# A change to a kernel

A Trainium2 kernel in Tile. Each change is traced through the code before it is run; then its result is given, and at the end why.

## The inputs

From the reference program:

~~~python
D_MODEL = 1024
BATCH = 1
SEQ = 256
DEPTH = 2
GRID_W = 64
CTX_LEN = 256
HEAD_DIM = 64
ROPE_BASE = 10000.0
RMS_EPS = 1e-6
GLA_HEADS = 4
GLA_DK = 32
GLA_DV = 64
GLA_LR = 16
GLA_NORMALIZER = 16.0
GLA_CHUNK = 64
DIFF_HEADS = 4
DIFF_HD = 64
DIFF_QB = 128
NA_HEADS = 4
NA_HD = 64
WIN_R = 8
WIN_C = 16
GLA_QK = GLA_HEADS * GLA_DK
GLA_V = GLA_HEADS * GLA_DV
DIFF_QK = DIFF_HEADS * 2 * DIFF_HD
DIFF_V = DIFF_HEADS * 2 * DIFF_HD
NA_W = NA_HEADS * NA_HD
MIX_WIDTH = GLA_V + DIFF_V + NA_W
IN_NAMES = ('gq', 'gk', 'gv', 'gg', 'gdf', 'gdb', 'dq', 'dk', 'dv', 'nq', 'nk', 'nv')
IN_SIZES = (GLA_QK, GLA_QK, GLA_V, GLA_V, GLA_LR, GLA_LR, DIFF_QK, DIFF_QK, DIFF_V, NA_W, NA_W, NA_W)
IN_COLS = sum(IN_SIZES)
FFN_DENSE = 2816
N_EXPERTS = 8
TOP_K = 2
FFN_EXPERT = 3584
N_DENSE = (DEPTH + 1) // 2
N_MOE = DEPTH // 2
kernel_name = 'hymba_gla_diff_natten_moe_prefix_dit'
_drawn_inputs = setup_inputs
def setup_inputs(seed: int = 0) -> dict:
    key = jax.random.key(seed)
    ks = jax.random.split(key, 24)
    f32 = jnp.float32
    nrm = lambda k, shape, s: jax.random.normal(k, shape, f32) * s
    D = D_MODEL
    return {
        'x': nrm(ks[0], (BATCH, SEQ, D), 1.0),
        'c': nrm(ks[1], (BATCH, D), 1.0),
        'ctx': nrm(ks[2], (BATCH, CTX_LEN, D), 1.0),
        'c_ctx': nrm(ks[3], (D,), 1.0),
        'w_mod': nrm(ks[4], (DEPTH, D, 6 * D), 0.5 * D ** -0.5),
        'b_mod': nrm(ks[5], (DEPTH, 6 * D), 0.01),
        'g_norm1': 1.0 + nrm(ks[6], (DEPTH, D), 0.1),
        'g_norm2': 1.0 + nrm(ks[7], (DEPTH, D), 0.1),
        'w_in': nrm(ks[8], (DEPTH, D, IN_COLS), D ** -0.5),
        'gla_w_dec_up': nrm(ks[9], (DEPTH, 2, GLA_LR, GLA_QK), GLA_LR ** -0.5),
        'gla_b_dec': nrm(ks[10], (DEPTH, 2, GLA_QK), 0.1),
        'gla_g_norm': 1.0 + nrm(ks[11], (DEPTH, GLA_DV), 0.1),
        'diff_lambda': nrm(ks[12], (DEPTH, 4, DIFF_HD), 0.1),
        'diff_g_norm': 1.0 + nrm(ks[13], (DEPTH, 2 * DIFF_HD), 0.1),
        'na_rpb': nrm(ks[14], (DEPTH, NA_HEADS, 2 * WIN_R - 1, 2 * WIN_C - 1), 0.1),
        'w_out': nrm(ks[15], (DEPTH, MIX_WIDTH, D), MIX_WIDTH ** -0.5),
        'w_ffn_gate': nrm(ks[16], (N_DENSE, D, FFN_DENSE), D ** -0.5),
        'w_ffn_up': nrm(ks[17], (N_DENSE, D, FFN_DENSE), D ** -0.5),
        'w_ffn_down': nrm(ks[18], (N_DENSE, FFN_DENSE, D), FFN_DENSE ** -0.5),
        'w_router': nrm(ks[19], (N_MOE, D, N_EXPERTS), D ** -0.5),
        'w_moe_gate': nrm(ks[20], (N_MOE, N_EXPERTS, D, FFN_EXPERT), D ** -0.5),
        'w_moe_up': nrm(ks[21], (N_MOE, N_EXPERTS, D, FFN_EXPERT), D ** -0.5),
        'w_moe_down': nrm(ks[22], (N_MOE, N_EXPERTS, FFN_EXPERT, D), FFN_EXPERT ** -0.5),
        'g_final': 1.0 + nrm(ks[23], (D,), 0.1),
    }
def setup_inputs(seed=0):
    import zlib
    import numpy as np
    out = dict(_drawn_inputs(seed))
    spreads = {}
    factors = {'b_mod': 3.014,
     'gla_b_dec': 6.884,
     'gla_g_norm': 3.104,
     'diff_lambda': 4.234,
     'na_rpb': 33.234}
    for name, (base, spread) in spreads.items():
        noise = np.random.default_rng([zlib.crc32(name.encode()), seed]).standard_normal(out[name].shape)
        drawn = base * np.exp(spread * noise) if base else spread * noise
        out[name] = __import__('jax').numpy.asarray(drawn.astype(out[name].dtype))
    for name, factor in factors.items():
        out[name] = (out[name] * factor).astype(out[name].dtype)
    return out
~~~

## The kernel

This version passes the check below. Parts that the changes do not touch are left out, as marked.

~~~python
import math
from contextlib import ExitStack
import numpy as np
import concourse.bass as bass
import concourse.tile as tile
from concourse import mybir
from concourse.bass import ds, ts
from concourse.masks import make_identity
from concourse._compat import with_exitstack
F32 = mybir.dt.float32
F32R = mybir.dt.float32r
U32 = mybir.dt.uint32
I32 = mybir.dt.int32
AF = mybir.ActivationFunctionType
ALU = mybir.AluOpType
AX = mybir.AxisListType
PSUM = bass.MemoryType.PSUM
P = 128
D = 1024
KD = 8
NL = 256
NT = 512
FD = 2816
FE = 3584
NE = 8
EPS = 1e-6
PRI = 1
FILLS = "21011010111002110010110011100|11|11100021101|00|2101101110212121110|2".split("|")
PF = (1, 3)
NBIG = 4
FB = 896
FK = FB // 128
CAPS = [P] * NBIG + [P // 2] * (NE - NBIG)
LN_EXP = "natural_log_exp_and_others"
C_GQ, C_GV, C_GD, C_DQ, C_DK, C_DV, C_NQ, C_NK, C_NV = 0, 256, 768, 800, 1312, 1824, 2336, 2592, 2848
TAB = {}
TAB_N = 0
# ... lines 38 to 41 left out
TAB_C = TAB["triu"][0]
TAB_D = TAB["scF"][0] - TAB_C
def host_consts():
    t = np.zeros((P, TAB_N), np.float32)
    def put(name, v):
        o, n = TAB[name]
        t[:, o:o + n] = np.asarray(v, np.float32).reshape(-1, n)
# ... lines 49 to 75 left out
    same = (p[:, None] // 64) == (p[None, :] // 64)
# ... lines 77 to 84 left out
):
    nc = tc.nc
    act = nc.scalar.activation
    tt = nc.vector.tensor_tensor
# ... lines 89 to 91 left out
    def f32(ap):
        return ap.bitcast(F32)
    const = ctx.enter_context(tc.tile_pool(name="const", bufs=1))
    ident = const.tile([P, P], F32, name="ident")
    make_identity(nc, ident)
    ones = const.tile([P, P], F32, name="ones")
    nc.vector.memset(ones, 1.0)
    eps_t = const.tile([P, 1], F32, name="eps_t")
    nc.vector.memset(eps_t, EPS)
    res = ctx.enter_context(tc.tile_pool(name="res", bufs=1))
    xT = res.tile([P, KD, NT], F32, name="xT")
    vT = const.tile([P, 2, P], F32, name="vT")
    modT = [const.tile([P, 48, 2], F32, name=f"modT{l}") for l in range(2)]
    Sz = const.tile([P, KD, 32], F32, name="Sz")
    nc.gpsimd.memset(Sz, 0.0)
    big = ExitStack()
    wk = big.enter_context(tc.tile_pool(name="wk", bufs=2))
    hp = big.enter_context(tc.tile_pool(name="hp", bufs=1))
    wp = big.enter_context(tc.tile_pool(name="wp", bufs=2))
    pmm = big.enter_context(tc.tile_pool(name="pmm", bufs=2, space=PSUM))
    ptp = big.enter_context(tc.tile_pool(name="ptp", bufs=2, space=PSUM))
    psc = big.enter_context(tc.tile_pool(name="psc", bufs=4, space=PSUM))
    def tmp(name):
        return wk.tile([P, 512], F32, tag="t", name=name, bufs=8)
    def bank(pool, name):
        return pool.tile([P, 512], F32, tag="b", name=name)
    def load_w(dram, kk, n):
        w32 = wp.tile([P, 2048], F32, tag="w32", name="w32", bufs=3)
        wh = wp.tile([P, 2048], F32R, tag="wh", name="wh", bufs=2)
        wl = wp.tile([P, 2048], F32R, tag="wl", name="wl", bufs=2)
        m = kk * n
        with tc.high_priority(offset=PRI):
            nc.sync.dma_start(w32[:, :m].rearrange("p (k n) -> p k n", n=n), dram)
            act(wh[:, :m], w32[:, :m], AF.Copy)
            tt(wl[:, :m], w32[:, :m], f32(wh[:, :m]), ALU.subtract)
        return (wh[:, :m].rearrange("p (k n) -> p k n", n=n),
                wl[:, :m].rearrange("p (k n) -> p k n", n=n))
    def mm3(ps, stat, mov, first, last):
        (sh, sl), (mh, ml) = stat, mov
        mm(ps, lhsT=sh, rhs=mh, start=first, stop=False)
        mm(ps, lhsT=sh, rhs=ml, start=False, stop=False)
        mm(ps, lhsT=sl, rhs=mh, start=False, stop=last)
# ... lines 134 to 149 left out
    sp = sps.enter_context(tc.tile_pool(name="sp", bufs=14))
    xld = []
    for t in range(4):
        xld.append(sp.tile([P, D], F32, tag="ld", name="xld"))
        nc.sync.dma_start(xld[t], (x if t < 2 else ctxt)[0, (t % 2) * P:(t % 2) * P + P, :])
    ssq0 = const.tile([P, 4], F32, name="ssq0")
    for t in range(4):
        jk = wp.tile([P, 1024], F32, tag="wmod", name="sqj", bufs=3)
# ... lines 158 to 176 left out
    sc_e = const.tile([P, 16], F32, name="sc_e")
# ... lines 178 to 182 left out
    def mod_finish(l, c0, ps, n):
        row = tmp("mrow")
        act(row[:, :n], ps[:, :n], AF.Copy)
        pt = bank(ptp, "ptmod")
        nq = n // P
        for q in range(nq):
            nc.tensor.transpose(pt[:, q * P:(q + 1) * P], row[:, q * P:(q + 1) * P], ident)
        mt = modT[l][:, c0 // P:c0 // P + nq, :]
        nc.vector.reduce_sum(mt, pt[:, :n].rearrange("p (q g s) -> p q s g", g=4, s=32)[:, :, 0:2, :], axis=AX.X)
        tt(mt, mt, bmT[l][:, c0 // P:c0 // P + nq].unsqueeze(2).to_broadcast([P, nq, 2]), ALU.add)
    def mod_cols(l, c0, n, pool=None):
        ps = bank(psc, "psmod")
        for k0 in (0, 4):
            if pool:
                w32 = pool.tile([P, D], F32, tag="ld", name="wmod0")
            else:
                w32 = wp.tile([P, 1024], F32, tag="wmod", name="wmod", bufs=3)
# ... lines 200 to 206 left out
    Amod = const.tile([P, 2, 2, KD, 2], F32, name="Amod")
    def make_A(l, n, ks=(0, 2, 4, 6)):
        g = (g1T if n == 0 else g2T)[l]
        o = 8 if n == 0 else 32
        for k in ks:
            a = Amod[:, l, n, k:k + 2]
            nc.vector.tensor_scalar_add(a, modT[l][:, o + k:o + k + 2, :], 1.0)
            tt(a, a, g[:, k:k + 2].unsqueeze(2).to_broadcast([P, 2, 2]), ALU.mult)
    def sumsq(acc, k, W):
        sq = tmp("sq")
        dst = acc[0] if k == 0 else sq
        act(dst[:, :W], xT[:, k, :W], AF.Square)
        if k == KD - 1:
            acc.append(sq)
        elif k:
            tt(acc[0][:, :W], acc[0][:, :W], sq[:, :W], ALU.add)
    def norm_rstd(acc, W):
        ps = bank(psc, "psn")
        for i in range(2):
            mm(ps[:, :W], lhsT=ones, rhs=acc[i][:, :W], start=i == 0, stop=i == 1)
        r = tmp("rstd")
        act(r[:, :W], ps[:, :W], AF.Ln, bias=eps_t, scale=1.0 / D)
        act(r[:, :W], r[:, :W], AF.Exp, scale=-0.5)
        return r
    def h_tiles():
        return (hp.tile([P, KD, NT], F32R, tag="hH", name="hH"),
                hp.tile([P, KD, NT], F32R, tag="hL", name="hL"))
    def norm_mod(l, n, r, W, h, ks=range(KD)):
        hH, hL = h
        o = 0 if n == 0 else 24
        for k in ks:
            t = tmp("nt")
            for s in range(W // NL):
                cs = slice(s * NL, s * NL + NL)
                sh = modT[l][:, o + k, s:s + 1]
                stt(t[:, cs], xT[:, k, cs], Amod[:, l, n, k, s:s + 1], r[:, cs], op0=ALU.mult, op1=ALU.mult)
                act(hH[:, k, cs], t[:, cs], AF.Identity, bias=sh)
                stt(hL[:, k, cs], t[:, cs], sh, f32(hH[:, k, cs]), op0=ALU.add, op1=ALU.subtract)
    def tb(name, src=None, base=0):
        o, n = TAB[name]
        return (src if src is not None else tab)[:, o - base:o - base + n]
    flip = [0]
    def copy_bal(dst, src, scale=None):
        flip[0] ^= 1
        if flip[0]:
            act(dst, src, AF.Copy, scale=1.0 if scale is None else scale)
        elif scale is None:
            nc.vector.tensor_copy(dst, src)
        else:
            nc.vector.tensor_scalar_mul(dst, src, scale)
    def win(l, c0, n):
        return w_in[l, :, c0:c0 + n].rearrange("(k p) n -> p k n", p=P)
    class FirstProj:
        def __init__(self, l, W):
            self.l, self.W = l, W
        def load(self):
            g32 = tmp("g32")[:, :256]
            g = wk.tile([P, 512], F32R, tag="t", name="gdw", bufs=8)
            nc.sync.dma_start(g32.rearrange("p (k n) -> p k n", n=32), win(self.l, C_GD, 32))
            gv = g.rearrange("p (k s n) -> p k s n", s=2, n=32)
            g3 = g32.rearrange("p (k n) -> p k n", n=32)
            act(gv[:, :, 0], g3, AF.Copy)
            tt(gv[:, :, 1], g3, f32(gv[:, :, 0]), ALU.subtract)
            self.ws = [g.rearrange("p (k n) -> p k n", n=64), load_w(win(self.l, C_GQ, 256), KD, 256)]
            self.ps = [bank(psc, "psp"), bank(pmm, "psp"), bank(pmm, "psp")]
        def load_v(self):
            self.wv = load_w(win(self.l, C_GV, 256), KD, 256)
        def run(self, h, ks):
            for k in ks:
                for j in range(2):
                    mm(self.ps[0][:64, :], lhsT=self.ws[0][:, k, :], rhs=h[j][:, k, :], start=k == 0 and j == 0, stop=k == KD - 1 and j == 1)
                for i, wc in ((1, self.W), (2, NT)):
                    m0, w = (i - 1) * P, self.ws[1]
                    mm3(self.ps[i][:, :wc], (w[0][:, k, m0:m0 + P], w[1][:, k, m0:m0 + P]),
                        (h[0][:, k, :wc], h[1][:, k, :wc]), k == 0, k == KD - 1)
        def out(self, dsts):
            for i, (d, n) in enumerate(zip(dsts, (64, P, P))):
                copy_bal(d[:n], self.ps[i][:n, :d.shape[1]])
# ... lines 285 to 303 left out
    def proj_tok(l, h, c0, ncols, tiles, dst, w0=None):
        hH, hL = h
        for b0 in range(0, ncols, 256):
            w = w0 or load_w(win(l, c0 + b0, 256), KD, 256)
            for t in tiles:
                ps = bank(pmm, "psq")
                for k in range(KD):
                    mm3(ps[:, :256], (hH[:, k, t * P:(t + 1) * P], hL[:, k, t * P:(t + 1) * P]),
                        (w[0][:, k, :], w[1][:, k, :]), k == 0, k == KD - 1)
                copy_bal(dst[:, t, b0:b0 + 256], ps[:, :256])
    def gla(l, h, fp, gqk, gv, gg, qdt, kit, stl, fill):
        full = l == 0
        QW = NT if full else NL
# ... lines 317 to 343 left out
        for d in range(2):
# ... lines 345 to 361 left out
            dec = wk.tile([P, 8], F32, tag="gdec", name="gdec")
# ... lines 363 to 384 left out
            S = None
            st = {}
            us = {}
            for tp in ((2, 0) if d == 0 else (2, 0)):
# ... lines 389 to 399 left out
                for n in order:
# ... lines 401 to 411 left out
                    S = Sn
# ... lines 413 to 416 left out
        for t in qt:
            parts = []
            for d in range(2):
# ... lines 420 to 424 left out
                am = (wk.tile([P, 512], F32, tag="att", name="gat", bufs=4) if d == 0 else tmp("gatb")).rearrange("p (h n) -> p h n", n=P)
# ... lines 426 to 432 left out
        for t in qt:
# ... lines 434 to 448 left out
            ss = wk.tile([P, 4], F32, tag="gss", name="gss")
# ... lines 450 to 458 left out
    def gla_mix(l, gg, mixH, mixL):
        for t in range(4 if l == 0 else 2):
            pt = bank(ptp, "pto")
            for j in range(2):
                nc.tensor.transpose(pt[:, j * P:(j + 1) * P], gg[:, t, j * P:(j + 1) * P], ident)
            pv = pt[:, :256].rearrange("p (j n) -> p j n", n=P)
            cs = slice(t * P, (t + 1) * P)
            act(mixH[:, 0:2, cs], pv, AF.Copy, scale=ggT[l])
            stt(mixL[:, 0:2, cs], pv, ggT[l], f32(mixH[:, 0:2, cs]), op0=ALU.mult, op1=ALU.subtract)
    def softmax_rows(ps, W, nsum, pe, col):
        mx = wk.tile([P, 1], F32, tag="mx", name="mx", bufs=6)
        nc.vector.tensor_reduce(mx, ps[:, :W], axis=AX.X, op=ALU.max, negate=True)
        act(pe[:, :W], ps[:, :W], AF.Exp, bias=mx, accum_out=nsum[:, col:col + 1])
    def transpose_keys(dst, qi, src, nk):
        pt = bank(ptp, "ptp")
        for kc in range(nk):
            nc.tensor.transpose(pt[:, kc * P:(kc + 1) * P], src[:, kc * P:(kc + 1) * P], ident)
        for j in range(0, nk, 2):
            copy_bal(dst[j // 2][:, :, qi * P:(qi + 1) * P],
                     pt[:, j * P:(j + 2) * P].rearrange("p (k n) -> p k n", n=P))
    def scores(name, q, k, W, q0, k0):
        ps = [bank(psc, name) for _ in range(2)]
        for m in range(2):
            r = slice(64 * m, 64 * m + 64)
            mm(ps[m][:, :W], lhsT=q[r, q0:q0 + P], rhs=k[r, k0:k0 + W], start=True, stop=True)
        return ps
    def rope(z, h0):
        pr = bank(psc, "psr")
        for j in range(2):
            mm(pr[:, j * NL:(j + 1) * NL], lhsT=tb("rot"), rhs=z[:, h0 + j, :NL], start=True, stop=True)
        t1 = tmp("rt1").rearrange("p (j n) -> p j n", n=NL)
        t2 = tmp("rt2").rearrange("p (j n) -> p j n", n=NL)
        tt(t1, z[:, h0:h0 + 2, :NL], tb("cos").unsqueeze(1).to_broadcast([P, 2, NL]), ALU.mult)
        tt(t2, pr.rearrange("p (j n) -> p j n", n=NL), tb("sin").unsqueeze(1).to_broadcast([P, 2, NL]), ALU.mult)
        tt(z[:, h0:h0 + 2, :NL], t1, t2, ALU.add)
    def diff(l, dq, dk, dv, heads, fill):
        for h in heads:
            for s in range(2 if l == 0 else 1):
                k0 = 0 if s == 0 else NL
                W = NT - k0
                nk = W // P
                aT = [wk.tile([P, 512], F32, tag="att", name="aT", bufs=4).rearrange("p (k n) -> p k n", n=NL)
                      for _ in range(nk // 2)]
                for qi in range(2):
                    pe = []
                    sm = wk.tile([P, 2], F32, tag="sm", name="sm", bufs=4)
# ... lines 505 to 527 left out
    def na_bias_load(l):
        nb = zp.tile([P, 2, 4, 4, 64], F32, tag="z5", name="nbias")
        base = rpb[l]
        for qi in range(2):
            for rr in range(2):
                for h in range(4):
                    src = bass.AP(base.tensor, base.offset + h * 465 + (4 + 2 * qi + rr) * 31 - 48,
                                  [[1, 64], [31, 4], [1, 64]])
                    nc.gpsimd.dma_start(nb[64 * rr:64 * rr + 64, qi, h], src)
        return nb
    def na_bias_mask(nb):
        nmask = tmp("nmask")
        nc.scalar.dma_start(nmask, k_tab[:, TAB["namask"][0]:TAB["namask"][0] + 512])
        bias = []
        for qi in range(2):
            bv = nb[:, qi].rearrange("p h r c -> p h (r c)")
            stt(bv, bv, 1.0, nmask[:, qi * NL:(qi + 1) * NL].unsqueeze(1).to_broadcast([P, 4, NL]),
                op0=ALU.mult, op1=ALU.add)
            bias.append(bv)
        return bias
    def na(l, nq, nk_, nv, bias, fill):
        began = False
        for s in range(2 if l == 0 else 1):
            k0 = 0 if s == 0 else NL
            W = NT - k0
            nk = W // P
            for hp_ in range(2):
                aTs = [[wk.tile([P, 512], F32, tag="att", name="nT", bufs=4).rearrange("p (k n) -> p k n", n=NL)
                        for _ in range(nk // 2)] for _ in range(2)]
                for qi in range(2):
                    ps2 = scores("psn_", nq[:, hp_], nk_[:, hp_], W, s * NL + qi * P, k0)
                    for hh in range(2):
# ... lines 560 to 562 left out
                        sm = wk.tile([P, 2], F32, tag="sm", name="smn", bufs=4)
# ... lines 564 to 579 left out
    def residual(ps, l, g0, m, W):
        for s in range(W // NL):
            cs = slice(s * NL, s * NL + NL)
            stt(xT[:, m, cs], ps[:, cs], modT[l][:, g0 + m, s:s + 1], xT[:, m, cs], op0=ALU.mult, op1=ALU.add)
    def mixer(l, h, fp, fill):
        nonlocal zp
        W = NT if l == 0 else NL
        zs = ExitStack()
        zr = ExitStack()
        zp = zs.enter_context(tc.tile_pool(name="zp", bufs=1, reuse_waits="tile"))
        zq = zr.enter_context(tc.tile_pool(name="zq", bufs=1, side="right", reuse_waits="tile"))
        gqk = zp.tile([P, W + NT], F32, tag="z0", name="gqk")
        gv = zp.tile([P, 4, 256], F32, tag="z1", name="gv")
        gg = zp.tile([P, W // P, 256], F32, tag="z2", name="gg")
        dq = zp.tile([P, 4, W], F32, tag="dq", name="dq")
        qdt = zp.tile([P, 2, W], F32, tag="z3", name="qdt")
        st0 = zp.tile([P, 7, 256], F32, tag="z5", name="st0")
        dk = zq.tile([P, 4, NT], F32, tag="dk", name="dk")
        dv = zq.tile([P, 4, NT], F32, tag="dv", name="dv")
        kit = zq.tile([P, 2, W], F32, tag="z4", name="kit")
        st1 = zq.tile([P, 7 if l == 0 else 6, 256], F32, tag="z6", name="st1")
# ... lines 601 to 617 left out
        nq = zp.tile([P, 2, W], F32, tag="z0", name="nq")
        nk_ = zp.tile([P, 2, NT], F32, tag="z3", name="nk")
        nv = zp.tile([P, 4, 256], F32, tag="z1", name="nv")
# ... lines 621 to 628 left out
        mH = hp.tile([P, KD, NT], F32R, tag="hH", name="mH")
        mL = hp.tile([P, KD, NT], F32R, tag="hL", name="mL")
        def split(ks):
            for k in ks:
                sv = dq[:, k - 2, :W] if k < 6 else nq[:, k - 6, :W]
                act(mH[:, k, :W], sv, AF.Copy)
                tt(mL[:, k, :W], sv, f32(mH[:, k, :W]), ALU.subtract)
# ... lines 636 to 656 left out
    def ffn(h, fill):
        hH, hL = h
        fs = ExitStack()
        fp = fs.enter_context(tc.tile_pool(name="fp", bufs=12))
        acc = None
        for f0, f1 in ((0, 12), (12, 22)):
            gs = []
            for fb in range(f0, f1, 2):
                wg = load_w(wf_g[0, :, fb * P:(fb + 2) * P].rearrange("(k p) n -> p k n", p=P), KD, 256)
                wu = load_w(wf_u[0, :, fb * P:(fb + 2) * P].rearrange("(k p) n -> p k n", p=P), KD, 256)
                for fi in range(2):
# ... lines 668 to 676 left out
                    gh = fp.tile([P, NT], F32R, tag="gh", name="gh")
                    gl = fp.tile([P, NT], F32R, tag="gl", name="gl")
# ... lines 679 to 696 left out
    def filler(todo, plan):
        plan = list(plan)
        def fill():
            for _ in range(int(plan.pop(0)) if plan else 0):
                if todo:
                    todo.pop(0)()
        return fill
    def pool(name, bufs=1, **kw):
        return ctx.enter_context(tc.tile_pool(name=name, bufs=bufs, reuse_waits="tile", **kw))
# ... lines 706 to 709 left out
    def open_ring():
        nonlocal mr32, wr, tab2
        mr32 = pool("mr32", 1, side="right")
        wr = mr32.tile([P, KD, 32], F32, name="wr")
        nc.gpsimd.memset(wr, 0.0)
        nc.gpsimd.dma_start(wr[:, :, 0:NE], w_router[0].rearrange("(k p) e -> p k e", p=P))
        tab2 = mr32.tile([P, TAB_D], F32, name="tab2")
        nc.gpsimd.dma_start(tab2, k_tab[:, TAB_C:TAB_C + TAB_D])
    def ring_tile(nm):
        return mr32.tile([P, 2048], F32, tag=nm, name="e32")
    def convert(i, w32, dram, kk, n, pl):
        wh = pl.tile([P, 2048], F32R, tag="wh", name="eh")
        wl = pl.tile([P, 2048], F32R, tag="wl", name="el")
# ... lines 723 to 738 left out
    def prefetch(i):
        nonlocal mpr
        if i == 0:
            mpr = pool("mpr", 2, side="right")
        ready[i] = convert(i, ring_tile(f"r{i}"), wm_g[0, 0, i * 512:(i + 1) * 512, 0:512].rearrange("(k p) n -> p k n", p=P), 4, 512, mpr)
# ... lines 744 to 751 left out
    def start_mods(k0):
        mod_cols(0, P * k0, 256, sp)
        mod_cols(0, D + P * k0, 256, sp)
# ... lines 755 to 766 left out
    lamc = const.tile([P, 2], F32, name="lamc")
# ... lines 768 to 770 left out
    lsum = const.tile([P, 4], F32, name="lsum")
# ... lines 772 to 777 left out
    gdl = const.tile([P, 2], F32, name="gdl")
# ... lines 779 to 781 left out
    tabp = big.enter_context(tc.tile_pool(name="tabp", bufs=1))
    tab = tabp.tile([P, TAB_C], F32, name="tab")
    nc.sync.dma_start(tab, k_tab[:, 0:TAB_C])
    mskF = tabp.tile([P, 2, P], U32, name="mskF")
    nc.sync.dma_start(mskF, k_mask)
    todo = [lambda j=j: mod_cols(0, 256 * j, 256) for j in range(8, 24)]
    todo += [lambda j=j: mod_cols(1, 256 * j, 256) for j in range(24)]
    acc = mixer(0, h, fp, filler(todo, FILLS[0]))
    make_A(0, 1)
# ... lines 791 to 796 left out
    acc = ffn(h, filler(todo, FILLS[2]))
    tc.keep_in_program_order(nc.scalar.preload_act_table_set(LN_EXP))
    make_A(1, 0)
    fill = filler(todo, FILLS[3])
# ... lines 801 to 820 left out
    mp = pool("mp")
    mpc = pool("mpc")
    mp2 = pool("mp2")
    mpw = pool("mpw")
    mp3 = pool("mp3")
    pgu = pool("pgu", 1, space=PSUM)
    pdn = pool("pdn", 1, space=PSUM)
    pmt = pool("pmt", 2, space=PSUM)
    slots = {"w": lambda: mpw.tile([P, 2048], F32, tag="w32", name="e32"),
             "c": lambda: mpc.tile([P, 2048], F32, tag="w32", name="e32"),
             "xh": lambda: mp.tile([P, 2048], F32, tag="xeH0", name="e32"),
             "xl": lambda: mp.tile([P, 2048], F32, tag="xeL0", name="e32"),
             "xt": lambda: mp2.tile([P, 2048], F32, tag="xtk", name="e32"),
             "y": lambda: mp2.tile([P, 2048], F32, tag="y", name="e32"),
             "xc": lambda: xT[:, :, NL:NT]}
    first = ["r0", "r1", "r2", "w", "c", "r0", "r1", "xh", "xl", "xt", "y", "r2", "xc"]
    ring = ["w", "c", "r0", "r1", "xh", "xl", "xt", "y", "r2", "xc"]
    until = {"xc": 36, "xt": 42, "y": 42, "xh": 62, "xl": 62}
    htH = mp.tile([P, 2, D], F32R, name="htH")
    htL = mp.tile([P, 2, D], F32R, name="htL")
    S = mp.tile([P, 2, NE, P], F32R, name="S")
    gates = mp.tile([P, 2, NE], F32, name="gates")
    posm = mp.tile([P, 2, NE], F32, name="posm")
    lg = mp.tile([P, 2, NE], F32, name="lg")
    sel = mp.tile([P, 2, NE], F32, name="sel")
    sc1 = mp.tile([P, 4], F32, name="sc1")
    cnt = mp.tile([P, NE], F32, name="cnt")
    posp = mp.tile([P, 2, NE], F32, name="posp")
    gatp = mp.tile([P, 2, NE], F32, name="gatp")
    perm = mp.tile([P, NE, NE], F32, name="perm")
    base = mp.tile([P, NE], F32, name="base")
    ordi = mp.tile([P, NE], I32, name="ordi")
    cnti = mp.tile([P, 1], I32, name="cnti")
    ssq = mp.tile([P, 2], F32, name="ssq")
    rank = mp2.tile([P, 2, NE, 2, NE], F32, name="rank")
    lgT = mp2.tile([P, NL], F32, name="lgT")
    plg = bank(pmt, "plg")
    for k in range(KD):
        g = 32 * (k % 4)
        mm(plg[g:g + 32, :NL], lhsT=wr[:, k, :], rhs=xT[:, k, NL:NT], start=k < 4, stop=k >= 4, skip_group_check=True)
    act(lgT, plg[:, :NL], AF.Copy)
    plt = bank(pmt, "plt")
    for t in range(2):
        nc.tensor.transpose(plt[:, t * P:(t + 1) * P], lgT[:, t * P:(t + 1) * P], ident)
    hts = []
    hpt = []
    for q in range(2):
        for t in range(2):
            if q == 0:
                hpt.append(pgu.tile([P, 2, 512], F32, tag="pg" if t == 0 else "pu", name="pht"))
            pt = hpt[t][:, q]
            for k in range(4):
                nc.tensor.transpose(pt[:, k * P:(k + 1) * P], xT[:, 4 * q + k, NL + t * P:NL + (t + 1) * P], ident)
            hts.append((t, slice(q * 512, (q + 1) * 512), pt))
    nc.vector.reduce_sum(lg, plt[:, 0:2 * P].rearrange("p (t g s) -> p t s g", g=4, s=32)[:, :, 0:NE, :], axis=AX.X)
    a0 = lg.unsqueeze(2).to_broadcast([P, 2, NE, NE])
# ... lines 877 to 883 left out
    def split_h(i0, n):
        for t, cs, pt in hts[i0:i0 + n]:
            tc.keep_in_program_order(act(htH[:, t, cs], pt, AF.Copy))
            tc.keep_in_program_order(tt(htL[:, t, cs], pt, f32(htH[:, t, cs]), ALU.subtract))
    split_h(0, 1)
    ppos = bank(pmt, "ppos")
    mm(ppos[:, 0:16], lhsT=tb("triu", tab2, TAB_C), rhs=sel.rearrange("p t e -> p (t e)"), start=True, stop=False,
       skip_group_check=True)
    mm(ppos[:, 8:16], lhsT=ones, rhs=sel[:, 0, :], start=False, stop=True, skip_group_check=True)
    stt(posm, ppos[:, 0:16].rearrange("p (t e) -> p t e", e=NE), 1.0, sel, op0=ALU.add, op1=ALU.mult)
    def onehots(e0, n, pos):
        return tt(S[:, :, e0:e0 + n, :], tb("iota", tab2, TAB_C).rearrange("p (a b n) -> p a b n", a=1, b=1).to_broadcast([P, 2, n, P]),
           pos[:, :, e0:e0 + n].unsqueeze(3).to_broadcast([P, 2, n, P]), ALU.is_equal)
    def onehots_twice():
        n = NE - NBIG
        it = tb("iota", tab2, TAB_C)[:, 0:P // 2].rearrange("p (a b n) -> p a b n", a=1, b=1).to_broadcast([P, n, 2, P // 2])
        for t in range(2):
            tt(S[:, t, NBIG:NE, :].rearrange("p e (d n) -> p e d n", d=2), it,
               posp[:, t, NBIG:NE].rearrange("p (e a b) -> p e a b", a=1, b=1).to_broadcast([P, n, 2, P // 2]), ALU.is_equal)
    tc.keep_in_program_order(onehots(0, 1, posm))
    split_h(1, 3)
    nc.vector.reduce_max(sc1[:, 0:2], lg, axis=AX.X)
# ... lines 906 to 911 left out
    xtk = mp2.tile([P, 2, D], F32, tag="xtk", name="xtk")
    ga2b, y32, gfb, ga2s = xT[:, 0:4, NL:NT], xT[:, 4:8, NL:NT], xT[:, 0:4, 0:NL], xT[:, 6:8, 0:NL]
    def part(ap, o):
        return ap[:, 2 * o:2 * o + 2]
    def half(ap):
        return ap.rearrange("p (a n) -> p a n", n=NL)
    def order_experts():
# ... lines 919 to 922 left out
        key = mp.tile([P, NE], F32, name="key")
        nc.vector.tensor_copy(key, cnt)
        nc.vector.memset(key[:, 0:1], 2.0 * NL)
        rk = mp.tile([P, NE, 2, NE], F32, name="rk")
# ... lines 927 to 931 left out
        rank1 = mp.tile([P, NE], F32, name="rank1")
# ... lines 933 to 936 left out
        for src, dst in ((posm, posp), (gates, gatp)):
            w = mp.tile([P, 2, NE, NE], F32, tag="pw", name="pw")
# ... lines 939 to 941 left out
    def order_index():
        i8 = tb("iota", tab2, TAB_C)[:, 0:NE]
        capr = tb("cap", tab2, TAB_C)
        w = mp.tile([P, 2, NE, NE], F32, tag="pw", name="pw")
        o = mp.tile([P, NE], F32, name="o")
# ... lines 947 to 952 left out
        over = mp.tile([P, NE], F32, name="over")
        tt(over, cnt, base, ALU.subtract)
        ov = mp.tile([P, 1], F32, name="ov")
# ... lines 956 to 959 left out
    def load_order():
        for p in range(1, NE):
            which[p] = nc.values_load(ordi[0:1, p:p + 1], engines=(mybir.EngineType.SP,), min_val=0, max_val=NE - 1)
    def add_x():
        for t in range(2):
            for q in range(2):
                pt = bank(pmt, "pxt")
                for k in range(4):
                    nc.tensor.transpose(pt[:, k * P:(k + 1) * P], xT[:, 4 * q + k, t * P:(t + 1) * P], ident)
                cs = slice(q * 512, (q + 1) * 512)
                tt(xtk[:, t, cs], xtk[:, t, cs], pt, ALU.add)
    def row_bc(dst, col):
        for q in range(2):
            pt = bank(pmt, "pbc")
            for k in range(4):
                mm(pt[:, k * P:(k + 1) * P], lhsT=col(4 * q + k).to_broadcast([P, P]), rhs=ident, start=True, stop=True)
            copy_bal(part(dst, q), half(pt))
    def slot32(i):
        if i < len(first):
            nm = first[i]
        else:
            nm = ring.pop(0)
            while i >= until.get(nm, i + 1):
                nm = ring.pop(0)
            ring.append(nm)
        return slots[nm]() if nm in slots else ring_tile(nm)
    def load_e(dram, kk, n):
        i = n_load[0]
        n_load[0] += 1
        wh, wl = ready[i] if i in ready else convert(i, slot32(i), dram, kk, n, (mpr, mpr, mpc)[i % 3])
        return wh.rearrange("p (k n) -> p k n", n=n), wl.rearrange("p (k n) -> p k n", n=n)
    def xe_tiles(g):
        return [mp.tile([P, KD, 256], F32R, tag=f"xe{c}{g}", name=f"xe{c}") for c in "HL"]
# ... lines 993 to 1006 left out
    def gather_small():
        n = (NE - NBIG) * (P // 2)
        xs = mp.tile([P, KD, n], F32, tag="xeH1", name="xs")
        for m in range(0, KD, 2):
            pt = bank(pmt, "pga")
            for mi in range(2):
                for i, (src, t) in enumerate(((htH, 0), (htL, 0), (htH, 1), (htL, 1))):
                    mm(pt[:, mi * n:(mi + 1) * n], lhsT=src[:, t, (m + mi) * P:(m + mi + 1) * P],
                       rhs=S[:, t, NBIG:NE, 0:P // 2], start=i == 0, stop=i == 3)
            copy_bal(xs[:, m:m + 2, :], pt.rearrange("p (m n) -> p m n", n=n))
        return xs
    def gate_up(w_ap, xe, j, ps):
        for half in range(2):
            w = load_e(w_ap[half * 512:(half + 1) * 512, j * 512:(j + 1) * 512].rearrange("(k p) n -> p k n", p=P), 4, 512)
            for k in range(4):
                mm3(ps, (xe[0][:, 4 * half + k, :], xe[1][:, 4 * half + k, :]), (w[0][:, k, :], w[1][:, k, :]),
                    half == 0 and k == 0, half == 1 and k == 3)
        return ps
    def act_mul(pg, pu):
        g = mp2.tile([P, 512], F32, tag="eg", name="eg", bufs=2)
        act(g, pg, AF.Silu)
        tt(g, g, pu, ALU.mult)
        return g
    def g_T(g):
        pt = bank(pmt, "pgt")
        for q in range(4):
            nc.tensor.transpose(pt[:, q * P:(q + 1) * P], g[:, q * P:(q + 1) * P], ident)
        gh = mp2.tile([P, 4, P], F32R, tag="gth", name="gth", bufs=2)
        gl = mp2.tile([P, 4, P], F32R, tag="gtl", name="gtl", bufs=2)
        pv = pt.rearrange("p (q n) -> p q n", n=P)
        act(gh, pv, AF.Copy)
        tt(gl, pv, f32(gh), ALU.subtract)
        return gh, gl
    NJ = FE // 512
    def down(w_ap, gt, j, pds):
        for half in range(2):
            w = load_e(w_ap[j * 512 + half * 256:j * 512 + (half + 1) * 256, :].rearrange("(k p) n -> p k n", p=P), 2, D)
            for k in range(2):
                q = 2 * half + k
                for (sh, mh, a, z) in ((0, 0, True, False), (0, 1, False, False), (1, 0, False, True)):
                    for o in range(2):
                        mm(pds[o], lhsT=gt[sh][:, q, :], rhs=w[mh][:, k, o * 512:(o + 1) * 512],
                           start=a and j == 0 and q == 0, stop=z and j == NJ - 1 and q == 3)
    def down_cols(w_ap, gt, pds, o):
        r0 = (NJ - 1) * 512
        w = load_e(w_ap[r0:r0 + 512, o * 512:(o + 1) * 512].rearrange("(k p) n -> p k n", p=P), 4, 512)
        for q in range(4):
            mm3(pds[o], (gt[0][:, q, :], gt[1][:, q, :]), (w[0][:, q, :], w[1][:, q, :]), False, q == 3)
    def scatter_pre(Sf, gate_col):
        pt = bank(pmt, "pst")
        for t in range(2):
            nc.tensor.transpose(pt[:, t * P:(t + 1) * P], f32(Sf(t)), ident)
        for t in range(2):
            mm(pt[:, 256:257], lhsT=f32(Sf(t)), rhs=gate_col(t), start=t == 0, stop=t == 1)
        ST = mp2.tile([P, 256], F32R, tag="ST", name="ST", bufs=2)
        nc.vector.tensor_copy(ST, pt[:, 0:256])
        gs = mp.tile([P, 1], F32, tag="gs", name="gs", bufs=2)
        nc.vector.tensor_copy(gs, pt[:, 256:257])
        return ST, gs, mp2.tile([P, 2, D], F32R, tag="y", name="yHL")
    def scatter_half(sc, pds, o, first=False):
        ST, gs, yHL = sc
        yo = part(y32, o)
        cs = slice(o * 512, (o + 1) * 512)
        yH, yL = yHL[:, 0, cs], yHL[:, 1, cs]
        stt(yo, half(pds[o]), gs, part(ga2b, o), op0=ALU.mult, op1=ALU.mult)
        act(half(yH), yo, AF.Copy)
        tt(half(yL), yo, half(f32(yH)), ALU.subtract)
        for t in range(2):
            py = bank(pmt, "py")
            mm(py, lhsT=ST[:, t * P:(t + 1) * P], rhs=yH, start=True, stop=False)
            mm(py, lhsT=ST[:, t * P:(t + 1) * P], rhs=yL, start=False, stop=True)
            if first:
                copy_bal(xtk[:, t, cs], py)
            else:
                tt(xtk[:, t, cs], xtk[:, t, cs], py, ALU.add)
    def expert(xe, wg, wu, wd, Sf, gate_col, tail, hooks=None, first=False, end=None):
        pds = None
        prev = None
        pgs, pus = [pgu.tile([P, 2, 512], F32, tag=tag, name=tag) for tag in ("pg", "pu")]
        for j in range(NJ):
            pg = gate_up(wg, xe, j, pgs[:, j % 2])
            if prev is not None:
                gt = g_T(prev)
            elif tail:
                tail[0]()
            pu = gate_up(wu, xe, j, pus[:, j % 2])
            g = act_mul(pg, pu)
            if prev is not None:
                if pds is None:
                    pds = [pdn.tile([P, 512], F32, tag=f"pd{o}", name="pd") for o in range(2)]
                down(wd, gt, j - 1, pds)
            elif tail:
                tail[1]()
            prev = g
            for f in (hooks or {}).get(j, ()):
                f()
        last = []
        def t0():
            last.append(g_T(prev))
        def t1():
            if end:
                tc.keep_in_program_order(nc.scalar.preload_act_table_set(LN_EXP))
                sc = scatter_pre(Sf, gate_col)
                new_xg()
                for o in range(2):
                    down_cols(wd, last[0], pds, o)
                    scatter_half(sc, pds, o)
                    end(o)
                return
            down(wd, last[0], NJ - 1, pds)
            sc = scatter_pre(Sf, gate_col)
            for o in range(2):
                scatter_half(sc, pds, o, first)
        return t0, t1
    def load_raw(dram, kk, n):
        i = n_load[0]
        n_load[0] += 1
        w32 = slot32(i)
        assert len(w32.shape) == 2
        wv = w32[:, :kk * n].rearrange("p (k n) -> p k n", n=n)
        nc.sync.dma_start(wv, dram)
        return wv
    def expert_small(xs, wg, wu, wd, e, tail, hooks, end=None):
        H = P // 2
        xv = xs[:, :, (e - NBIG) * H:(e - NBIG + 1) * H]
        pd = [None]
        HB = FB // 2
        NB = FE // FB
        def g_Ts(g):
            pt = bank(pmt, "pgt")
            for q in range(FK):
                nc.tensor.transpose(pt[:, q * H:(q + 1) * H], g[0:H, q * P:(q + 1) * P], ident[0:H, 0:H])
            gt = mp2.tile([P, FK, H], F32, tag="gts", name="gts")
            copy_bal(gt, pt[:, 0:FK * H].rearrange("p (q n) -> p q n", n=H))
            return gt
        def down_s(gt, j):
            if pd[0] is None:
                pd[0] = pdn.tile([P, 512], F32, tag=f"pd{e % 2}", name="pds")
            for q0 in range(0, FK, 2):
                kn = min(2, FK - q0)
                r0 = j * FB + q0 * P
                w = load_raw(wd[r0:r0 + kn * P, :].rearrange("(k p) n -> p k n", p=P), kn, D)
                for k in range(kn):
                    q = q0 + k
                    for o in range(2):
                        mm(pd[0][H * o:H * o + H, :], lhsT=gt[:, q, :], rhs=w[:, k, o * 512:(o + 1) * 512],
                           start=j == 0 and q == 0, stop=j == NB - 1 and q == FK - 1, skip_group_check=True)
        prev = None
        for j in range(NB):
            ps = pgu.tile([P, 2, 512], F32, tag=("pg", "pu")[j % 2], name="pgs")
            for c in range(KD // 2):
                ws = [load_raw(w_ap[c * 256:(c + 1) * 256, j * FB:(j + 1) * FB].rearrange("(k p) n -> p k n", p=P), 2, FB)
                      for w_ap in (wg, wu)]
                for k in range(2):
                    kk = 2 * c + k
                    for b in range(2):
                        for o in range(2):
                            mm(ps[H * o:H * o + H, b, 0:HB], lhsT=xv[:, kk, :], rhs=ws[o][:, k, b * HB:(b + 1) * HB],
                               start=kk == 0, stop=kk == KD - 1, skip_group_check=True)
                if c == 1:
                    if prev is not None:
                        gt = g_Ts(prev)
                    elif tail:
                        tail[0]()
            g = mp2.tile([P, FB], F32, tag="es", name="es")
            for b in range(2):
# ... lines 1173 to 1175 left out
            if prev is not None:
                down_s(gt, j - 1)
            elif tail:
                tail[1]()
            prev = g
            for f in (hooks or {}).get(j, ()):
                f()
        last = []
        def t0():
            last.append(g_Ts(prev))
        def t1():
            if end:
                tc.keep_in_program_order(nc.scalar.preload_act_table_set(LN_EXP))
                new_xg()
            down_s(last[0], NB - 1)
            pt = bank(pmt, "pst")
            for t in range(2):
                nc.tensor.transpose(pt[:, t * P:(t + 1) * P], f32(S[:, t, e, :]), ident)
            for t in range(2):
                mm(pt[:, 256:257], lhsT=f32(S[:, t, e, :]), rhs=gatp[:, t, e:e + 1], start=t == 0, stop=t == 1)
            ST = mp2.tile([P, 256], F32, tag="ST", name="STs", bufs=2)
            nc.vector.tensor_copy(ST, pt[:, 0:256])
            gs = mp.tile([P, 1], F32, tag="gs", name="gs", bufs=2)
            nc.vector.tensor_copy(gs, pt[:, 256:257])
            yo = part(y32, e % 2)
            stt(yo, half(pd[0]), gs, ga2s, op0=ALU.mult, op1=ALU.mult)
            for t in range(2):
                pys = []
                for o in range(2):
                    py = bank(pmt, "py")
                    mm(py, lhsT=ST[H * o:H * o + H, t * P:(t + 1) * P], rhs=yo[H * o:H * o + H], start=True, stop=True)
                    pys.append(py)
                for o in range(2):
                    cs = slice(o * 512, (o + 1) * 512)
                    tt(xtk[:, t, cs], xtk[:, t, cs], pys[o], ALU.add)
            if end:
                for o in range(2):
                    end(o)
        return t0, t1
    xg = None
    def new_xg():
        nonlocal xg
        xg = mp.tile([P, 2, D], F32, tag="xeH0", name="xg")
    ssq4 = mp.tile([P, 2, 2], F32, name="ssq4")
    junk = xT[:, 4:6, 0:NL]
    def square(o):
        for t in range(2):
            xo = half(xtk[:, t, o * 512:(o + 1) * 512])
            act(junk, xo, AF.Square, accum_out=ssq4[:, t, o:o + 1])
            tt(half(xg[:, t, o * 512:(o + 1) * 512]), xo, part(gfb, o), ALU.mult)
    def finish():
        tt(ssq, ssq4[:, :, 0], ssq4[:, :, 1], ALU.add)
        act(ssq, ssq, AF.Ln, bias=eps_t, scale=1.0 / D)
        act(ssq, ssq, AF.Exp, scale=-0.5)
        for t in range(2):
            for o in range(2):
                cs = slice(o * 512, (o + 1) * 512)
                xo = xg[:, t, cs]
                if o == 0:
                    act(xo, xo, AF.Copy, scale=ssq[:, t:t + 1])
                else:
                    nc.vector.tensor_scalar_mul(xo, xo, ssq[:, t:t + 1])
                (nc.scalar if o == 0 else nc.sync).dma_start(out[0, t * P:(t + 1) * P, cs], xo)
    def gather_at(e, n, xe, o=0):
        return gather(lambda t: S[:, t, e:e + n, :].rearrange("p e n -> p (e n)"), n * P, xe, o)
    xes = {}
    x01 = xe_tiles(1)
    gather_at(0, 1, x01)
    def gather_pair():
        xes[2] = gather_at(2, 2, xe_tiles(0))
    def gather_rest():
        xes[NBIG] = gather_small()
    def stack_ga2():
        for o in range(2):
            hs = slice(64 * o, 64 * o + 64)
            nc.vector.tensor_copy(ga2s[hs], part(ga2b, o)[hs])
    plan = {(0, 1): [order_experts], (0, 2): [order_index, lambda: onehots(1, 1, posp)], (0, 4): [lambda: gather_at(1, 1, x01, P), load_order],
            (0, 6): [lambda: row_bc(ga2b, lambda k: modT[1][:, 40 + k, 0:1])],
            (1, 1): [lambda: onehots(2, 2, posp)], (1, 4): [gather_pair],
            (2, 3): [add_x], (2, 5): [stack_ga2],
            (3, 1): [onehots_twice], (3, 4): [gather_rest],
            (4, 3): [lambda: row_bc(gfb, lambda k: gfT[:, k:k + 1])]}
    tail = None
    for e in range(NE):
        if e == 0:
            ws = [w[0, 0] for w in (wm_g, wm_u, wm_d)]
        else:
            ws = [w[0, ds(which[e], 1)].rearrange("o a b -> (o a) b") for w in (wm_g, wm_u, wm_d)]
        hooks = {j: f for (ee, j), f in plan.items() if ee == e}
        if e >= NBIG:
            tail = expert_small(xes[NBIG], *ws, e, tail, hooks, square if e == NE - 1 else None)
            continue
        xe, h = (x01, e * P) if e < 2 else (xes[2], (e - 2) * P)
        xv = (xe[0][:, :, h:h + P], xe[1][:, :, h:h + P])
        gt_ = gates if e == 0 else gatp
        tail = expert(xv, *ws, lambda t, e=e: S[:, t, e, :], lambda t, e=e, g=gt_: g[:, t, e:e + 1], tail, hooks, e == 0)
    tail[0]()
    tail[1]()
    finish()
    cv = nc.values_load(cnti[0:1, 0:1], min_val=0, max_val=NL)
    with tc.If(cv > 0):
        pc = mp3.tile([P, 2], F32, name="pc")
        gc = mp3.tile([P, 2], F32, name="gc")
        bc = mp3.tile([P, 1], F32, name="bc")
        S2 = mp3.tile([P, 2, P], F32R, name="S2")
        xe2 = xe_tiles(1)
        for blk in range(2):
            with tc.For_i(0, NE, 1) as ei:
# ... lines 1284 to 1287 left out
                for t in range(2):
                    ts_(S2[:, t, :], tb("iota", tab2, TAB_C), pc[:, t:t + 1], None, op0=ALU.is_equal)
                gather(lambda t: S2[:, t, :], P, xe2)
                xv = (xe2[0][:, :, 0:P], xe2[1][:, :, 0:P])
                sq_ = lambda w: w[0, ds(ei, 1)].rearrange("o a b -> (o a) b")
                for f in expert(xv, sq_(wm_g), sq_(wm_u), sq_(wm_d), lambda t: S2[:, t, :], lambda t: gc[:, t:t + 1], None):
                    f()
        new_xg()
        for o in range(2):
            square(o)
        finish()
_INS = ['x', 'c', 'ctx', 'c_ctx', 'w_mod', 'b_mod', 'g_norm1', 'g_norm2', 'w_in', 'gla_w_dec_up', 'gla_b_dec',
        'gla_g_norm', 'diff_lambda', 'diff_g_norm', 'na_rpb', 'w_out', 'w_ffn_gate', 'w_ffn_up', 'w_ffn_down',
        'w_router', 'w_moe_gate', 'w_moe_up', 'w_moe_down', 'g_final']
_OUTS = [((1, 256, 1024), 'float32')]
def kernel(**inputs):
# ... lines 1304 to 1312 left out
    for name, v in vals.items():
        a = _np.ascontiguousarray(v)
        arrays[f"in_{name}_dram"] = a
        args.append(nc.dram_tensor(f"in_{name}_dram", a.shape, _mybir.dt.from_np(a.dtype), kind="ExternalInput").ap())
    for i, (shape, dtype) in enumerate(_OUTS):
        dt = _mybir.dt.from_np(_np.dtype(dtype))
        args.append(nc.dram_tensor(f"out_{i}_dram", shape, dt, kind="ExternalOutput").ap())
# ... lines 1320 to 1325 left out
~~~

## The check

Each version is built for the chip and then run in the instruction-level simulator with its race detector on. The run must end, and the outputs must be finite and agree with the reference within bounds. A version can fail by a data race, a semaphore race, a deadlock, NaN or inf, wrong values, a read of memory that it has not written, or a refusal by the build. The simulator fills memory that was never written with NaN and refuses most reads of bytes that still belong to an earlier tile. Tile gives a tile its slot at its first write; tiles of one tag take their slots in the order in which the code first writes them, while other ready work may be reordered; a deadlock over slots is found when the kernel is built.

## Change 1, to the kernel above

~~~diff
--- before.py
+++ after.py
@@ -828,6 +828,11 @@
     pmt = pool("pmt", 2, space=PSUM)
     slots = {"w": lambda: mpw.tile([P, 2048], F32, tag="w32", name="e32"),
              "c": lambda: mpc.tile([P, 2048], F32, tag="w32", name="e32"),
+             "mh": lambda: mpr.tile([P, 2048], F32, tag="wh", name="e32"),
+             "ml": lambda: mpr.tile([P, 2048], F32, tag="wl", name="e32"),
+             "ch": lambda: mpc.tile([P, 2048], F32, tag="wh", name="e32"),
+             "cl": lambda: mpc.tile([P, 2048], F32, tag="wl", name="e32"),
+             "xm": lambda: mp.tile([P, 2048], F32, tag="xeL1", name="e32"),
              "xh": lambda: mp.tile([P, 2048], F32, tag="xeH0", name="e32"),
              "xl": lambda: mp.tile([P, 2048], F32, tag="xeL0", name="e32"),
              "xt": lambda: mp2.tile([P, 2048], F32, tag="xtk", name="e32"),
@@ -1135,7 +1140,7 @@
         def g_Ts(g):
             pt = bank(pmt, "pgt")
             for q in range(FK):
-                nc.tensor.transpose(pt[:, q * H:(q + 1) * H], g[0:H, q * P:(q + 1) * P], ident[0:H, 0:H])
+                nc.tensor.transpose(pt[:, q * H:(q + 1) * H], g.rearrange("p (n k) -> p k n", k=FK)[0:H, q], ident[0:H, 0:H])
             gt = mp2.tile([P, FK, H], F32, tag="gts", name="gts")
             copy_bal(gt, pt[:, 0:FK * H].rearrange("p (q n) -> p q n", n=H))
             return gt
@@ -1144,8 +1149,7 @@
                 pd[0] = pdn.tile([P, 512], F32, tag=f"pd{e % 2}", name="pds")
             for q0 in range(0, FK, 2):
                 kn = min(2, FK - q0)
-                r0 = j * FB + q0 * P
-                w = load_raw(wd[r0:r0 + kn * P, :].rearrange("(k p) n -> p k n", p=P), kn, D)
+                w = load_raw(wd[j * FB:(j + 1) * FB, :].rearrange("(p k) n -> p k n", k=FK)[:, q0:q0 + kn], kn, D)
                 for k in range(kn):
                     q = q0 + k
                     for o in range(2):
@@ -1153,6 +1157,8 @@
                            start=j == 0 and q == 0, stop=j == NB - 1 and q == FK - 1, skip_group_check=True)
         prev = None
         for j in range(NB):
+            if e == NBIG and j == 1:
+                ring.extend(["mh", "ml", "mh", "ml", "ch", "cl", "xm"])
             ps = pgu.tile([P, 2, 512], F32, tag=("pg", "pu")[j % 2], name="pgs")
             for c in range(KD // 2):
                 ws = [load_raw(w_ap[c * 256:(c + 1) * 256, j * FB:(j + 1) * FB].rearrange("(k p) n -> p k n", p=P), 2, FB)
@@ -1199,18 +1205,20 @@
             nc.vector.tensor_copy(gs, pt[:, 256:257])
             yo = part(y32, e % 2)
             stt(yo, half(pd[0]), gs, ga2s, op0=ALU.mult, op1=ALU.mult)
+            keep = tc.keep_in_program_order if end else lambda i: i
+            pys = {}
+            if end:
+                spare = [pgu.tile([P, 2, 512], F32, tag=tag, name="py") for tag in ("pg", "pu")]
             for t in range(2):
-                pys = []
                 for o in range(2):
-                    py = bank(pmt, "py")
+                    py = spare[o][:, t] if end else bank(pmt, "py")
                     mm(py, lhsT=ST[H * o:H * o + H, t * P:(t + 1) * P], rhs=yo[H * o:H * o + H], start=True, stop=True)
-                    pys.append(py)
+                    pys[t, o] = py
                 for o in range(2):
                     cs = slice(o * 512, (o + 1) * 512)
-                    tt(xtk[:, t, cs], xtk[:, t, cs], pys[o], ALU.add)
+                    keep(tt(xtk[:, t, cs], xtk[:, t, cs], pys[t, o], ALU.add))
             if end:
-                for o in range(2):
-                    end(o)
+                end()
         return t0, t1
     xg = None
     def new_xg():
@@ -1218,11 +1226,14 @@
         xg = mp.tile([P, 2, D], F32, tag="xeH0", name="xg")
     ssq4 = mp.tile([P, 2, 2], F32, name="ssq4")
     junk = xT[:, 4:6, 0:NL]
-    def square(o):
+    def squares():
         for t in range(2):
-            xo = half(xtk[:, t, o * 512:(o + 1) * 512])
-            act(junk, xo, AF.Square, accum_out=ssq4[:, t, o:o + 1])
-            tt(half(xg[:, t, o * 512:(o + 1) * 512]), xo, part(gfb, o), ALU.mult)
+            for o in range(2):
+                act(junk, half(xtk[:, t, o * 512:(o + 1) * 512]), AF.Square, accum_out=ssq4[:, t, o:o + 1])
+        for t in range(2):
+            for o in range(2):
+                cs = slice(o * 512, (o + 1) * 512)
+                tc.keep_in_program_order(tt(half(xg[:, t, cs]), half(xtk[:, t, cs]), part(gfb, o), ALU.mult))
     def finish():
         tt(ssq, ssq4[:, :, 0], ssq4[:, :, 1], ALU.add)
         act(ssq, ssq, AF.Ln, bias=eps_t, scale=1.0 / D)
@@ -1263,7 +1274,7 @@
             ws = [w[0, ds(which[e], 1)].rearrange("o a b -> (o a) b") for w in (wm_g, wm_u, wm_d)]
         hooks = {j: f for (ee, j), f in plan.items() if ee == e}
         if e >= NBIG:
-            tail = expert_small(xes[NBIG], *ws, e, tail, hooks, square if e == NE - 1 else None)
+            tail = expert_small(xes[NBIG], *ws, e, tail, hooks, squares if e == NE - 1 else None)
             continue
         xe, h = (x01, e * P) if e < 2 else (xes[2], (e - 2) * P)
         xv = (xe[0][:, :, h:h + P], xe[1][:, :, h:h + P])
@@ -1272,6 +1283,7 @@
     tail[0]()
     tail[1]()
     finish()
+    ring[:] = [nm for nm in ring if nm in ("w", "c", "r0", "r1", "r2")]
     cv = nc.values_load(cnti[0:1, 0:1], min_val=0, max_val=NL)
     with tc.If(cv > 0):
         pc = mp3.tile([P, 2], F32, name="pc")
@@ -1293,8 +1305,7 @@
                 for f in expert(xv, sq_(wm_g), sq_(wm_u), sq_(wm_d), lambda t: S2[:, t, :], lambda t: gc[:, t:t + 1], None):
                     f()
         new_xg()
-        for o in range(2):
-            square(o)
+        squares()
         finish()
 _INS = ['x', 'c', 'ctx', 'c_ctx', 'w_mod', 'b_mod', 'g_norm1', 'g_norm2', 'w_in', 'gla_w_dec_up', 'gla_b_dec',
         'gla_g_norm', 'diff_lambda', 'diff_g_norm', 'na_rpb', 'w_out', 'w_ffn_gate', 'w_ffn_up', 'w_ffn_down',
~~~

### Trace

1. The hunks in order.
- `slots` gains "mh", "ml" (mpr tags wh, wl), "ch", "cl" (mpc tags wh, wl) and "xm" (mp tag xeL1), all [P, 2048] F32.
- `g_Ts` transposes columns of `g` at stride 7 instead of blocks of 128.
- `down_s` loads rows of `wd` as `(p k)` with k=7 instead of `(k p)`.
- At `e == NBIG and j == 1`, `ring` is extended by seven names.
- In the small expert's tail, `pys` becomes a dict. With `end`, the products go to pgu tiles pg/pu instead of pmt, the adds are kept in order, and `end()` is called once.
- `square(o)` becomes `squares()`, with four Squares and then four kept multiplies.
- The last expert passes `squares`; after `finish()` the ring is filtered; the If block calls `squares()`.

2. Do the slot tiles fit tags that already exist? `convert` makes `pl.tile([P, 2048], F32R, tag="wh")` and the wl twin, and `load_e` passes `(mpr, mpr, mpc)[i % 3]`, so both tags live in both pools. 2048 F32 is 8192 bytes, the same as F32R. xeL1 comes from `xe_tiles(1)`, [P, 8, 256], which is 2048 elements. There is no growth in space. `mpr` is set by `prefetch(0)` through nonlocal, and the lambdas read it only when called.

3. Can a raw load take a convert slot that a split weight still needs? Expert 3 is the last to use `load_e` in the main loop. Its tail still loads: `tail[0]` runs `g_T` at e=4, j=0, c=1, and `tail[1]` at the end of j=0 calls `down(wd, last[0], NJ - 1, pds)`, with two `load_e` calls. Both are traced before j=1, where `ring.extend` runs. So every wh/wl tile written by a convert in the main loop comes earlier in its tag's order than the first "mh". A later tile waits for the matmuls reading the older one, and those need only loads issued earlier on the sync queue. No cycle forms.

4. Do two "mh" entries suit the pool? mpr is `pool("mpr", 2, side="right")`, two slots per tag, and the ring has "mh" and "ml" twice each. mpc is `pool("mpc")`, bufs 1, with "ch" and "cl" once. Even a wrong count would only make a DMA wait for the prior tile's reads.

5. Ring contents when extended: each large expert makes 7*4 gate/up loads and 7*2 down loads, 42; four make 168. `until` drops xc at 36, xt and y at 42, xh and xl at 62, so w, c, r0, r1, r2 remain, plus seven, giving twelve. `until.get(nm, i + 1)` returns i+1 for new names, so `i >= i + 1` is false and they stay. The 3-D "xc" is gone, so `assert len(w32.shape) == 2` holds. A load is at most 2*1024 = 2048 or 2*896 = 1792 columns.

6. Is xeL1 still in use at e=4? `x01[1]` is read for e < 2 only (`xe, h = (x01, e * P) if e < 2`). `gather_small` writes `xs` under "xeH1", another tag, and xs is what experts 4..7 read. So xeL1 is idle, and the first xm write waits for expert 1's matmuls. The If block's `xe_tiles(1)` comes after the last xm.

7. Do the stride-7 transpose and the new row order agree? `g.rearrange("p (n k) -> p k n", k=FK)[0:H, q]` has elements g[s, 7n+q], n = 0..127, shape [64, 128]. For q=0 the last column is 889; for q=6 it is 895, the end of FB=896. After the transpose gt[n, q, s] = g[s, 7n+q]. The weights: `(p k) n -> p k n` gives w[p, k] = row j*896 + 7p + q0 + k, so for q = q0+k partition p holds row 7p+q. The contraction index matches at p=n. Trips q0=0, 2, 4 take kn=2, and q0=6 takes kn=1. Block j=3 ends at 4*896 = 3584 = FE. Every row is summed once.

8. Are those operands legal? Partition steps by one row of g, and the free dimension steps 28 bytes at four-byte alignment. It is a single-dimension read from SBUF. The DRAM pattern is [7168,128],[1024,kn],[1,1024], with a contiguous last dimension. The SBUF side has 128 partitions and fills [P, kn, 1024]. `which[e]` still only selects the expert. The column order of g inside a block is the natural one as far as printed; lines 1173 to 1175, which fill g, are left out and unchanged.

9. The tail's PSUM. `spare` takes pg and pu, [P, 2, 512] F32, 4 KiB per partition, two banks each. Their prior tiles are e=7's j=2 (pg) and j=3 (pu), consumed into `g`. First writes wait for the release. Is one tile written twice? (t,o) maps to spare[o][:, t]: (0,0) pg bank 0, (0,1) pu bank 0, (1,0) pg bank 1, (1,1) pu bank 1. There are four distinct banks and each matmul has start and stop true.

10. Row tiles: o=0 contracts partitions 0..63 and o=1 partitions 64..127. The Trainium skill's PSUM page says matmuls from different row tiles must not hit one bank at the same time. Here o=0 writes only pg and o=1 only pu, so they never share a bank. The vector adds read pg bank 0 while the matmul for t=1 writes bank 1; Tile orders any same-bank pair of two engines inside a tensor.

11. Does `keep` stall anything? `tt` returns its instruction, as `onehots` shows by returning it into `keep_in_program_order`. The order imposed is the source order: four adds, then four multiplies. The adds depend on py matmuls; the multiplies depend on xtk, on gfb (made at hook (4,3)) and on xg. xg is allocated by `new_xg()` earlier in t1, under xeH0, whose last earlier user is expert 3's input. Each dependency points backwards, so the order is feasible.

12. `squares` by values: for t, o it writes `ssq4[:, t, o]` from xtk half o, and xg[:, t, cs] from xtk times `part(gfb, o)`, the products of the old `square`. `junk` is xT[:, 4:6, 0:NL]; gfb is blocks 0:4 and ga2s 6:8, so no overlap. The junk writes all come from one engine and Tile tracks them. `finish` reads all four ssq4 columns and then scales xg, after the multiplies.

13. Stale callers: `expert` still has `end(o)`, but its calls pass no `end`, in the loop or in the If block. The If block's call is replaced. No printed call to `square` remains.

14. The If block: could "mh" collide there, as raw slot and as converted tile in one load? `ring[:]` keeps only w, c, r0, r1, r2, and the filter runs after the last `tail[1]()` and before `tc.If`. So the loop body sees the five names as before, possibly rotated. Its pg/pu tiles wait for the spares' adds.

15. One remaining place: `keep_in_program_order` now also occurs inside `tc.If`. The Trainium skill does not say how it behaves there. The order it asks for is the traced order, with no instruction asked to come before an earlier one, so the printed lines give no fault.

16. Weighing: no step ends in a fault. The riskiest new access is the reuse of convert slots for raw weights, closed by the extension at j == 1, after expert 3's final `down`, and by the ring filter before the If block. Second is the stride-7 pairing, closed by matching rows 7p+q on both sides. The forecast is a pass, with residual doubt over the kept instructions in the conditional.

Verdict before the run: it passes the check (chance of passing: 85 in 100).

### Result

The version passed the check. It also gave the right result on a Trainium2 chip.

## Why change 1 passed

A near version deadlocked:

~~~text
DeadlockException: Deadlock detected!
Tile eh_13434 (needed by I-13437, InstActivation from kernel.py::736) is waiting for a slot of tag 'wh' of pool 'mpc' (bufs=1); all of that tag's slots are held by e32_13433.
If the tiles on a line above must be live at the same time, raise bufs= for their tag or give some of them another tag.
  line 1330, in kernel: with _tile.TileContext(nc) as tc:
~~~

From that version to this one:

~~~diff
--- before.py
+++ after.py
@@ -1284,4 +1284,5 @@
     tail[1]()
     finish()
+    ring[:] = [nm for nm in ring if nm in ("w", "c", "r0", "r1", "r2")]
     cv = nc.values_load(cnti[0:1, 0:1], min_val=0, max_val=NL)
     with tc.If(cv > 0):
~~~

The change puts the convert tags `wh` and `wl` of `mpr` and `mpc` into `ring` as raw slots. That is safe while every load goes through `load_raw`. The If block returns to `load_e`, whose `convert` takes `slot32(i)` as its 32-bit source and then asks `(mpr, mpr, mpc)[i % 3]` for `wh` and `wl`.

If the source name is "ch" while the target pool is `mpc`, the source tile holds the only `wh` slot of that pool, and the conversion that must read it writes a tile waiting for the same slot.

The added line `ring[:] = [nm for nm in ring if nm in ("w", "c", "r0", "r1", "r2")]` stands after the `finish()` that follows the expert loop and before `tc.If`, so no borrowed name reaches `load_e` there.

The near version lacks only that line. Its message shows this case: `eh_13434`, needed by an InstActivation, waits for tag 'wh' of pool 'mpc' (bufs=1), held by `e32_13433`. The name `e32` is the raw slot tile and `eh` the converted one. The message does not say where the load stood, but the one differing line changes only the names drawn from `ring` after it, and those draws are all in the If block.

The trace in hindsight. The forecast was right. Step 14 decided it: it asked about "mh" as raw slot and converted tile in one load and closed it with the ring filter; the run showed the `mpc` twin, "ch". Step 3 closed the same risk in the main loop, since `ring.extend` runs after expert 3's last `down`. Step 4 is too broad: "Even a wrong count would only make a DMA wait for the prior tile's reads" takes a wait for a slot to be harmless, and the message shows one that is not, with the counts unchanged: a source tile holds the one `wh` slot its own conversion needs. Steps 3 and 14 lean on `convert`, partly left out. Recounted: 42 loads per large expert, 168 for the four, twelve names in the ring, row 7p+q on both sides. The build settles step 15's doubt about kept order inside `tc.If`.

To carry over. When a ring of staging slots borrows the tags that a conversion writes to, check that every later load that still converts, in conditional blocks too, cannot draw its source from the slot its own result needs; with bufs=1 that is a deadlock at build.
